# A change to a kernel

A Trainium2 kernel in Tile. Each change is traced through the code before it is run; then its result is given, and at the end why.

## The inputs

From the reference program:

~~~python
D_MODEL = 1024
BATCH = 1
SEQ = 256
DEPTH = 1
MIX_WIDTH = D_MODEL
HGRN_WIDTH = MIX_WIDTH // 2
HGRN_HEADS = 4
HGRN_HEAD_DIM = HGRN_WIDTH // HGRN_HEADS
HGRN_CHUNK = 64
POOL_WIDTH = MIX_WIDTH - HGRN_WIDTH
POOL_WINDOWS = (2, 4, 8, 16)
POOL_GROUP = POOL_WIDTH // len(POOL_WINDOWS)
IN_PROJ_WIDTH = 4 * HGRN_WIDTH + POOL_WIDTH
N_MEM = 256
XATTN_HEADS = 4
XATTN_HEAD_DIM = D_MODEL // XATTN_HEADS
N_EXPERTS = 32
TOP_K = 4
D_EXPERT = D_MODEL
SWIGLU_LIMIT = 7.0
SWIGLU_ALPHA = 1.702
MOE_BLOCK = 256
DEEPNORM_ALPHA = (2.0 * DEPTH) ** 0.25
DEEPNORM_BETA = (8.0 * DEPTH) ** -0.25
LN_EPS = 1e-5
RMS_EPS = 1e-6
kernel_name = "hgrn2_pool_memxattn_moe_deepnorm"
_drawn_inputs = setup_inputs
def setup_inputs(seed: int = 0) -> dict:
    key = jax.random.key(seed)
    ks = jax.random.split(key, 24)
    f32 = jnp.float32
    nrm = lambda k, shape, s: jax.random.normal(k, shape, f32) * s
    L, D, E, F = DEPTH, D_MODEL, N_EXPERTS, D_EXPERT
    return {
        "x": nrm(ks[0], (BATCH, SEQ, D), 1.0),
        "mem": nrm(ks[1], (BATCH, N_MEM, D), 1.0),
        "w_in": nrm(ks[2], (L, D, IN_PROJ_WIDTH), D ** -0.5),
        "lb_logits": nrm(ks[3], (L + 1, HGRN_WIDTH), 1.0),
        "hgrn_norm_w": 1.0 + nrm(ks[4], (L, HGRN_WIDTH), 0.02),
        "w_pool": nrm(ks[5], (L, len(POOL_WINDOWS), POOL_GROUP, POOL_GROUP), POOL_GROUP ** -0.5),
        "pool_scale": 1.0 + nrm(ks[6], (L, POOL_WIDTH), 0.1),
        "w_out": nrm(ks[7], (L, MIX_WIDTH, D), MIX_WIDTH ** -0.5 * DEEPNORM_BETA),
        "ln1_w": 1.0 + nrm(ks[8], (L, D), 0.02),
        "ln1_b": nrm(ks[9], (L, D), 0.02),
        "w_xq": nrm(ks[10], (L, D, D), D ** -0.5),
        "w_xk": nrm(ks[11], (L, D, D), D ** -0.5),
        "w_xv": nrm(ks[12], (L, D, D), D ** -0.5 * DEEPNORM_BETA),
        "w_xo": nrm(ks[13], (L, D, D), D ** -0.5 * DEEPNORM_BETA),
        "ln2_w": 1.0 + nrm(ks[14], (L, D), 0.02),
        "ln2_b": nrm(ks[15], (L, D), 0.02),
        "w_router": nrm(ks[16], (L, D, E), D ** -0.5),
        "b_router": nrm(ks[17], (L, E), 0.01),
        "w1": nrm(ks[18], (L, E, D, 2 * F), D ** -0.5),
        "b1": nrm(ks[19], (L, E, 2 * F), 0.02),
        "w2": nrm(ks[20], (L, E, F, D), F ** -0.5 * DEEPNORM_BETA),
        "b2": nrm(ks[21], (L, E, D), 0.02),
        "ln3_w": 1.0 + nrm(ks[22], (L, D), 0.02),
        "ln3_b": nrm(ks[23], (L, D), 0.02),
    }
def setup_inputs(seed=0):
    import zlib
    import numpy as np
    out = dict(_drawn_inputs(seed))
    spreads = {}
    factors = {'hgrn_norm_w': 3.66,
     'b_router': 3.906,
     'b1': 8.0,
     'b2': 6.47,
     'ln3_w': 2.827,
     'ln3_b': 2.91}
    for name, (base, spread) in spreads.items():
        noise = np.random.default_rng([zlib.crc32(name.encode()), seed]).standard_normal(out[name].shape)
        drawn = base * np.exp(spread * noise) if base else spread * noise
        out[name] = __import__('jax').numpy.asarray(drawn.astype(out[name].dtype))
    for name, factor in factors.items():
        out[name] = (out[name] * factor).astype(out[name].dtype)
    return out
~~~

## The kernel

This version passes the check below. Parts that the changes do not touch are left out, as marked.

~~~python
from contextlib import ExitStack
import concourse.bass as bass
import concourse.tile as tile
from concourse import mybir
from concourse._compat import with_exitstack
F32 = mybir.dt.float32
F32R = mybir.dt.float32r
BF16 = mybir.dt.bfloat16
I32 = mybir.dt.int32
U32 = mybir.dt.uint32
AF = mybir.ActivationFunctionType
ALU = mybir.AluOpType
AX = mybir.AxisListType
T, D, HD = 256, 1024, 128
NE, FE, CAP = 32, 1024, 64
XH = 4
ALPHA = 2.0 ** 0.25
# ... lines 18 to 89 stand in the diff
        return self
    def __call__(self, *args, **kwargs):
        return self
    def __getitem__(self, item):
        return self
    def __enter__(self):
        return self
# ... lines 97 to 107 stand in the diff
         b_router, w1, b1, w2, b2, ln3_w, ln3_b, out):
    nc = tc.nc
    V, S, G, PE = nc.vector, nc.scalar, nc.gpsimd, nc.tensor
    cst = ctx.enter_context(tc.tile_pool(name="cst", bufs=1))
    sm = ctx.enter_context(tc.tile_pool(name="sm", bufs=2))
    pe_pool = ctx.enter_context(tc.tile_pool(name="pick", bufs=1))
    pp = ctx.enter_context(tc.tile_pool(name="psum", bufs=8, space=bass.MemoryType.PSUM))
    count, box = [0], {"last_load": Blank()}
    def bank(shape=(128, 512)):
        count[0] += 1
        full = pp.tile([128, 512], F32, name=f"ps{count[0]}", tag="ps")
        if tuple(shape) == (128, 512):
            return full
        if len(shape) == 3:
            return full.rearrange("p (a b) -> p a b", a=shape[1])
        return full[: shape[0], : shape[1]]
    def dma(src):
        return lambda t: nc.sync.dma_start(out=t, in_=src)
    def wide(w, c0, c1, k0, k1):
        return w[0].rearrange("(k p) n -> p k n", p=128)[:, k0:k1, c0:c1]
    def last_w2(src):
        def go(t):
            box["last_load"] = nc.sync.dma_start(out=t, in_=src)
        return go
    def ln_src(w, b):
        def go(t):
            nc.sync.dma_start(out=t[:, 0, :], in_=w[0:1, :].to_broadcast([128, D]))
            nc.sync.dma_start(out=t[:, 1, :], in_=b[0:1, :].to_broadcast([128, D]))
        return go
    def halves(src):
        def go(t):
            n = t.shape[1] // 2
# ... lines 140 to 156 stand in the diff
            for n in range(4):
                r0 = row + 32 * (n % 2)
                nc.sync.dma_start(out=t[r0:r0 + 32, n // 2, :], in_=b1[0, :, 512 * n:512 * n + 512])
    def last_xv(src):
        def go(t):
            dma(src)(t)
            small_matrices()
        return go
    def last_f(src):
        def go(t):
            halves(src)(t)
            small_vectors()
        return go
    ring.load("x", [128, 2, D], halves(x[0].rearrange("(c p) d -> p c d", p=128)))
    ring.load("mem", [128, 2, D], dma(mem[0].rearrange("(c p) d -> p c d", p=128)))
    blocks = ("q", "f", "i", "g", "p", "xq0", "xq1")
    for b, name in enumerate(blocks[:5]):
        for j in range(2):
            src = wide(w_in, 512 * b, 512 * b + 512, 4 * j, 4 * j + 4)
            ring.load((name, j), [128, 4, 512], (dma if name != "f" else halves if j == 0 else last_f)(src))
    for name, w in (("xk", w_xk), ("xv", w_xv), ("out", w_out), ("xo", w_xo)):
        for j in range(4):
            src = wide(w, 0, D, 2 * j, 2 * j + 2)
            ring.load((name, j), [128, 2, D], last_xv(src) if (name, j) == ("xv", 3) else dma(src))
    for b in range(2):
        for j in range(2):
            ring.load((f"xq{b}", j), [128, 4, 512], dma(wide(w_xq, 512 * b, 512 * b + 512, 4 * j, 4 * j + 4)))
    ring.load("wpl", [128, 4, 128], dma(w_pool[0].rearrange("g c d -> c g d")))
# ... lines 185 to 197 stand in the diff
    xt = ring.take("x")
    ones = cst.tile([128, 128], BF16, name="ones")
    G.memset(ones, 1.0)
    mt_ = ring.get([128, 2048], I32)
    mf_ = mt_.bitcast(F32)
    tiny = mt_[:, 256:512].rearrange("p (l t) -> p l t", t=32)
# ... lines 204 to 206 left out
    G.iota(idx, pattern=[[1, 128]], base=0, channel_multiplier=0)
    pidx = cst.tile([128, 1], I32, name="pidx")
    G.iota(pidx, pattern=[[0, 1]], base=0, channel_multiplier=1)
    full = mf_[:, 1664:1792]
    V.tensor_copy(out=full, in_=idx)
    fidx = cst.tile([128, CAP + 1], F32, name="fidx")
    V.tensor_copy(out=fidx, in_=full[:, :CAP + 1])
    fp = cst.tile([128, 1], F32, name="fp")
    V.tensor_copy(out=fp, in_=pidx)
    ident = cst.tile([128, 128], F32, name="ident")
    V.tensor_scalar(out=ident, in0=full, scalar1=fp, scalar2=None, op0=ALU.is_equal)
    one1 = ident[0:1, 0:1].to_broadcast([1, 128])
    mhalf = cst.tile([128, 4], F32, name="mhalf")
    G.memset(mhalf, -0.5)
    slot1 = fidx[:, 1:CAP + 1]
    upper = cst.tile([128, 128], BF16, name="upper")
    def warm(n):
        ps = bank((128, 128))
        for _ in range(n):
            tc.keep_in_program_order(PE.matmul(ps, ones, ones, start=True, stop=True))
    def pow_half(o, i, n):
        G.tensor_tensor(out=o, in0=i, in1=mhalf[:, :n], op=ALU.pow)
    def level_mask(dst, l, src, cols, n):
        same, half = mt_[:, 768:768 + n], mt_[:, 1024:1024 + n]
        V.tensor_scalar(out=same, in0=src, scalar1=l, scalar2=None, op0=ALU.logical_shift_right)
        V.tensor_scalar(out=same, in0=same, scalar1=1, scalar2=None, op0=ALU.is_equal)
        V.tensor_scalar(out=half, in0=cols, scalar1=l, scalar2=1, op0=ALU.logical_shift_right, op1=ALU.bitwise_and)
        V.tensor_tensor(out=dst, in0=same, in1=half, op=ALU.mult)
# ... lines 235 to 246 left out
    class Operand:
        def __init__(self, parts, tiles=None):
            self.parts, self.tiles = parts, tiles or parts
        def __getitem__(self, item):
            return Operand([p[item] for p in self.parts])
        def put(self):
            ring.put(*self.tiles)
    class Halves:
        def __init__(self, shape):
            self.shape, self.half = shape, [None, None]
        def __getitem__(self, b):
            if self.half[b] is None:
                t = ring.get([128, 2] + self.shape, F32R)
                self.half[b] = Operand([t[:, 0], t[:, 1]], [t])
            return self.half[b]
        def put(self, *which):
            for b in which or (0, 1):
                self.half[b].put()
    class Features(Halves):
        def __init__(self):
            super().__init__([4, T])
        def __getitem__(self, item):
# ... lines 269 to 271 left out
            if isinstance(k, slice):
                b, k = k.start // 4, slice(k.start % 4, k.start % 4 + k.stop - k.start)
# ... lines 274 to 276 left out
    def product(ps, lhs, rhs, start, stop):
        a, b = lhs.parts, rhs.parts
        PE.matmul(ps, a[0], b[0], start=start, stop=False)
        PE.matmul(ps, a[0], b[1], start=False, stop=False)
        PE.matmul(ps, a[1], b[0], start=False, stop=stop)
    def in_order(ins):
        return tc.keep_in_program_order(ins)
    def store(dst, ps, pin=False):
        i = S.copy(out=dst.parts[0], in_=ps)
        if pin:
            in_order(i)
        i = V.tensor_tensor(out=dst.parts[1], in0=ps, in1=dst.parts[0].bitcast(F32), op=ALU.subtract)
        if pin:
            in_order(i)
    ready = {}
    follows = {}
    for seq in (["f", "q"], ["i", "g", "p", "xk", "xv"], ["out", "xq0", "xq1", "xo"]):
        keys = [(name, j) for name in seq for j in range(2 if name in blocks else 4)]
        for a, b in zip(keys, keys[1:]):
            follows[a] = b
    def prepare(key, pin=False):
        if key is None or key in ready:
# ... lines 299 to 305 stand in the diff
            if pin:
# ... lines 307 to 313 stand in the diff
        return ready[key]
    def projection(name, src, groups, consume, feature, phases=1):
        nt = 2 if name in blocks else 4
        kp = 8 // nt
        n = len({g[0] for g in groups})
        for ph in range(phases):
            mine = [g for g in groups if g[0] * phases // n == ph]
            ps = {}
            for j in range(nt):
                w = weight((name, j))
                for b, *_ in mine:
# ... lines 325 to 329 left out
                for i, ((b, first, last, place, cols, toks), q) in enumerate(steps):
                    k = kp * j + q
                    lhs, rhs = (w[:, q, cols], src[:, k, toks]) if feature else (src[:, k, toks], w[:, q, cols])
                    product(place(ps[b]), lhs, rhs, k == 0 and first, k == 7 and last)
                    if i % kp == kp - 1:
                        yield kp * (0.32 if feature else 0.64)
                if ph == phases - 1:
                    ready.pop((name, j)).put()
            for b in sorted(ps):
                consume(b, ps[b])
    def feature_major(name, src, consume):
        nf = 4 if name in blocks else 8
        groups = [(h // 2, h % 2 == 0, h % 2 == 1, (lambda h: lambda ps: ps[:, 256 * (h % 2):256 * (h % 2) + 256])(h),
                   slice(128 * h, 128 * h + 128), slice(0, T)) for h in range(nf)]
        return projection(name, src, groups, consume, True)
    def token_major(name, src, consume, phases=1):
        nn = 1 if name in blocks else 2
        groups = [(nn * c + n, True, True, lambda ps: ps, slice(512 * n, 512 * n + 512), slice(128 * c, 128 * c + 128))
                  for c in range(2) for n in range(nn)]
        return projection(name, src, groups, lambda i, ps: consume(i // nn, i % nn, ps), False, phases)
    def run(gen):
        for _ in gen:
            pass
    side, finished = [], set()
    def fill(us):
        while us > 0 and side:
            try:
                us -= next(side[0][1])
            except StopIteration:
                finished.add(side.pop(0)[0])
    def finish(name):
        while name not in finished:
            fill(0.01)
    def transposed(src, dst, c, pin=False):
        for j in range(2):
            ps = bank((128, 4, 128))
            for k in range(4):
                PE.transpose(ps[:, k, :], src[:, c, 128 * (4 * j + k):128 * (4 * j + k) + 128], ident)
            store(dst[:, 4 * j:4 * j + 4, 128 * c:128 * c + 128], ps, pin)
            yield 0.4
    xT = Features()
    warm(26)
    run(transposed(xt, xT, 0, True))
    rest = transposed(xt, xT, 1, True)
# ... lines 374 to 376 left out
    warm(12)
    prepare(("f", 1), True)
    with tc.issue_after(box["split"].ins):
        constants()
    vecT = cst.tile([128, 32], F32, name="vecT")
    lb = cst.tile([128, 4], F32, name="lb")
# ... lines 383 to 389 stand in the diff
        V.tensor_tensor(out=lmx, in0=vecT[:, 0:4], in1=vecT[:, 4:8], op=ALU.max)
        for r in range(2):
            V.tensor_tensor(out=le[:, r, :], in0=vecT[:, 4 * r:4 * r + 4], in1=lmx, op=ALU.subtract)
        S.activation(out=le, in_=le, func=AF.Exp)
        lsum = sm.tile([128, 4], F32, name="lsum")
        V.tensor_tensor(out=lsum, in0=le[:, 0, :], in1=le[:, 1, :], op=ALU.add)
# ... lines 396 to 398 left out
    kq = ring.get([128, 2, 4, T])
    ks, qp = kq[:, 0], kq[:, 1]
    raw = ring.get([128, 2, 4, T])
# ... lines 402 to 412 left out
    def take_q(a, ps):
        z = ps.rearrange("p (h t) -> p h t", h=2)
        S.copy(out=qr[:, 2 * a:2 * a + 2, :], in_=z)
# ... lines 416 to 418 left out
    sc = ring.get([128, 2, 4, 2, 128])
    scT = sc[:, 0]
    val = sc[:, 1].rearrange("p a b c -> p (a b c)").rearrange("p (c v) -> p c v", c=2)
    fb = ring.get([128, 2, 1024])
    gate = fb[:, 1].rearrange("p (c v) -> p c v", c=2)
    G.memset(scT, 0.0)
    mixT = Features()
    def take_gate(c, n, ps):
        S.activation(out=gate[:, c, :], in_=ps, func=AF.Sigmoid)
        V.tensor_tensor(out=gate[:, c, :], in0=gate[:, c, :], in1=ps, op=ALU.mult)
    def values():
        yield from token_major("i", xT, lambda c, n, ps: S.copy(out=val[:, c, :], in_=ps))
# ... lines 431 to 496 left out
        ps = bank((128, 4, 128))
# ... lines 498 to 506 left out
        ps = bank((128, 4, 128))
# ... lines 508 to 524 left out
        ps = small_scores(a, ks, qr)
# ... lines 526 to 556 left out
    ps = bank((128, 4, 128))
    for h in range(4):
        PE.matmul(ps[:, h, :], ks[:, h, 0:128], qp[:, h, 128:256], start=True, stop=True)
    S.copy(out=sxT, in_=ps)
# ... lines 561 to 565 left out
    for c in range(2):
        ps = bank((128, 4, 128))
# ... lines 568 to 578 left out
        ops.append((ps, rr))
    for c, (ps, rr) in enumerate(ops):
        for h in range(4):
            vv = slice(128 * h, 128 * h + 128)
            V.scalar_tensor_tensor(out=rec[:, c, vv], in0=ps[:, h, :], scalar=rr[:, h:h + 1], in1=gate[:, c, vv],
                                   op0=ALU.mult, op1=ALU.mult)
    fill(9)
    for a in range(2):
        ps = bank((128, 4, 128))
        for h in range(2):
            for c in range(2):
                hh = 2 * a + h
                PE.transpose(ps[:, 2 * h + c, :], rec[:, c, 128 * hh:128 * hh + 128], ident)
        for h in range(2):
            hh = 2 * a + h
            store_scaled(mixT[:, hh, :], ps[:, 2 * h:2 * h + 2, :].rearrange("p a b -> p (a b)"), vecT[:, 8 + hh:9 + hh])
    fill(2)
    finish("xk")
    fill(9)
    ring.put(mt_, kq, sc, fb, sx)
    def add_residual(dst, src, c, n, ps, st):
        nn = slice(512 * n, 512 * n + 512)
# ... lines 601 to 611 left out
        mean, rd = scale
        in_order(V.scalar_tensor_tensor(out=dst, in0=src, scalar=mean, in1=w, op0=ALU.subtract, op1=ALU.mult))
        V.scalar_tensor_tensor(out=dst, in0=dst, scalar=rd, in1=b, op0=ALU.mult, op1=ALU.add)
    def center(r, c, st):
        mean, rd = scale_of(st)
# ... lines 617 to 625 stand in the diff
            else:
                in_order(S.activation(out=dst[:, q, :], in_=ps[:, q, :], func=AF.Identity, scale=w, bias=b))
    def sublayer(name, src, res, norm, flip, early=None, gap=None, first=None):
        st = [sm.tile([128, 2, 6], F32, name="st") for _ in range(2)]
        w = {}
# ... lines 631 to 634 left out
        ps = [[bank(), bank()], [bank(), bank()]]
        for j in range(2):
# ... lines 637 to 640 left out
            ready.pop((name, j)).put()
            if first:
                first(j)
        src.put(0)
# ... lines 645 to 654 left out
        for j in range(2, 4):
            ready.pop((name, j)).put()
# ... lines 657 to 661 left out
        src.put(1)
# ... lines 663 to 689 left out
        S.copy(out=b1s, in_=raw)
# ... lines 691 to 696 left out
        ps = bank((128, 2, 256))
# ... lines 698 to 712 left out
    def attend_out(c, a):
        pt = bank((128, 4, 128))
# ... lines 715 to 719 left out
        ps = bank((128, 2, 256))
# ... lines 721 to 761 left out
        ps = bank((128, NE))
        in_order(PE.matmul(ps, one1, brow, start=True, stop=False))
# ... lines 764 to 768 left out
        in_order(V.max(out=mx, in_=ps))
        mi = sm.tile([128, 8], U32, name="mi")
        in_order(V.max_index(out=mi, in_max=mx, in_values=ps))
        oh = pe_pool.tile([128, 4, NE], F32, name="oh", tag="pT", bufs=2)
        in_order(V.tensor_tensor(out=oh, in0=fidx[:, :NE].unsqueeze(1).to_broadcast([128, 4, NE]),
                                 in1=mi[:, 0:4].unsqueeze(2).to_broadcast([128, 4, NE]), op=ALU.is_equal))
# ... lines 775 to 777 left out
    def rank(c):
        rk = bank((128, NE))
        in_order(PE.matmul(rk, upper, selb[:, c, :], start=True, stop=c == 0))
        if c == 1:
            in_order(PE.matmul(rk, ones, selb[:, 0, :], start=False, stop=True))
        in_order(V.scalar_tensor_tensor(out=rm[:, c, :], in0=rk, scalar=1.0, in1=selb[:, c, :], op0=ALU.add,
                                        op1=ALU.mult))
# ... lines 785 to 795 left out
    def b2_src(t):
        for row, half, src in ((0, 0, b2[0]), (NE, 0, ln2_b), (64, 0, ln2_w), (96, 0, ln3_w), (96, 1, ln3_b)):
            nc.sync.dma_start(out=t[row:row + src.shape[0], half, :], in_=src)
    ring.load("b2", [128, 2, D], b2_src)
    def bias(ps, n, bias_of, start=True):
        in_order(PE.matmul(ps, bias_of(n), b1s[:, n // 2], start=start, stop=False))
    def biased(bias_of):
        ps = [bank() for _ in range(4)]
# ... lines 804 to 806 left out
    def selector(parts):
        sel = pe_pool.tile([128, 2, 2, CAP], F32R, name="sel", tag="sel")
        a, b = [p.unsqueeze(3).to_broadcast([128, 2, 2, CAP]) for p in parts]
        in_order(V.tensor_tensor(out=sel, in0=a, in1=b, op=ALU.add))
        return lambda n: sel[:, n % 2].rearrange("p s m -> p (s m)")
    def static_bias(i):
        rows = ident.rearrange("p (r q e) -> p r q e", r=2, q=2)
        return selector([rows[:, r, :, 2 * i:2 * i + 2] for r in range(2)])
    def flip_z(c):
        if c == 0:
            box["x2T"] = ring.get([128, 8, T])
        x2T = box["x2T"]
# ... lines 819 to 825 stand in the diff
        warm(16)
        lg.append(logits(0))
    sublayer("xo", oT, xt, center, flip_z, early=first_logits, gap=lambda: choose(0, lg[0]),
             first=later_heads)
    z2 = xt
    warm(24)
    def overflow():
        cps = bank((128, NE))
        for c in range(2):
            in_order(PE.matmul(cps, ones, selb[:, c, :], start=c == 0, stop=c == 1))
        cmax = cst.tile([128, 1], F32, name="cmax")
        in_order(V.reduce_max(out=cmax, in_=cps, axis=AX.X))
        in_order(V.tensor_scalar(out=cmax, in0=cmax, scalar1=float(CAP), scalar2=float(NP), op0=ALU.is_gt, op1=ALU.mult))
        trips = cst.tile([128, 1], I32, name="trips")
        in_order(V.tensor_copy(out=trips, in_=cmax))
        return trips
    def add_to_sum(yacc, scratch):
        b2t = box["b2t"] = ring.take("b2")
# ... lines 844 to 847 left out
        ps = bank((NE, 256))
        for c in range(2):
            in_order(PE.transpose(ps[:, 128 * c:128 * c + 128], gsel[:, c, :], ident))
        in_order(S.copy(out=gT[0:NE], in_=ps.rearrange("p (c t) -> p c t", c=2)))
        for n in range(2):
            nn = slice(512 * n, 512 * n + 512)
            wps = bank()
            in_order(PE.matmul(wps, alphas[64:65, :], b2t[64:65, 0, nn], start=True, stop=True))
            for c in range(2):
                ps = bank()
                in_order(PE.matmul(ps, gT[0:NE + 1, c, :], b2t[0:NE + 1, 0, nn], start=True, stop=True))
                in_order(V.tensor_tensor(out=yacc[:, c, nn], in0=yacc[:, c, nn], in1=ps, op=ALU.add))
                in_order(V.tensor_tensor(out=scratch[:, nn], in0=z2[:, c, nn], in1=wps, op=ALU.mult))
                in_order(V.tensor_tensor(out=yacc[:, c, nn], in0=yacc[:, c, nn], in1=scratch[:, nn], op=ALU.add))
    def last_vectors():
        b2t = box["b2t"]
        box["wb3"] = wb3 = ring.get([128, 2, D])
        for j in range(2):
            for n in range(2):
                nn = slice(512 * n, 512 * n + 512)
                ps = bank()
                in_order(PE.matmul(ps, ident[96:97, 96:97].to_broadcast([1, 128]), b2t[96:97, j, nn], start=True, stop=True))
                in_order(S.copy(out=wb3[:, j, nn], in_=ps))
        ring.put(b2t)
    xg = pe_pool.tile([128, 8, 128], F32, name="xg", tag="xg")
    def slots():
        return pe_pool.tile([128, 2, 2, CAP], F32, name="p1", tag="p1")
    def place(p1, c, rcol, base):
        return in_order(V.tensor_tensor(out=p1[:, c], in0=base.unsqueeze(1).to_broadcast([128, 2, CAP]),
                        in1=rcol.unsqueeze(2).to_broadcast([128, 2, CAP]), op=ALU.is_equal))
    def weigh(p1, gcol):
        ps = bank((128, 264))
        for c in range(2):
            in_order(PE.transpose(ps[:, 128 * c:128 * c + 128], p1[:, c].rearrange("p e s -> p (e s)"), ident))
        for c in range(2):
            in_order(PE.matmul(ps[:, 256:258], p1[:, c].rearrange("p e s -> p (e s)"), gcol[:, c, :], start=c == 0, stop=c == 1))
        pT = pe_pool.tile([128, 256], F32R, name="pT", tag="pT", bufs=2)
        gate = pe_pool.tile([128, 1], F32, name="gate", tag="gate", bufs=2)
        in_order(S.copy(out=pT, in_=ps[:, 0:256]))
        for s in range(2):
            in_order(S.copy(out=gate[CAP * s:CAP * s + CAP, :], in_=ps[CAP * s:CAP * s + CAP, 256 + s:257 + s]))
        return pT, gate
    def gather(ps, p1, c, banks=(0, 1)):
# ... lines 891 to 897 stand in the diff
                scaled(xg[:, 4 * j:4 * j + 4, :], ps[j], 4 * j, j == 1)
    def placed(rcol, base):
        p1 = slots()
        for c in range(2):
            place(p1, c, rcol[:, c, :], base)
        return p1
    def gathered(p1):
# ... lines 905 to 913 stand in the diff
                aside()
            for n in range(4):
# ... lines 916 to 922 stand in the diff
        halves = [slice(512 * n, 512 * n + 512) for n in range(2)]
        for n, nn in enumerate(halves):
            in_order(V.tensor_scalar(out=hb[:, 0, nn], in0=ps[n], scalar1=LIMIT, scalar2=None, op0=ALU.min))
            in_order(V.tensor_scalar(out=hb[:, 1, nn], in0=ps[2 + n], scalar1=LIMIT, scalar2=-LIMIT, op0=ALU.min, op1=ALU.max))
        yield
        for nn in halves:
            in_order(V.scalar_tensor_tensor(out=hb[:, 1, nn], in0=hb[:, 1, nn], scalar=1.0, in1=hb[:, 0, nn],
                                   op0=ALU.add, op1=ALU.mult))
# ... lines 931 to 963 stand in the diff
        yacc = box["yacc"]
        ps = bank((128, nn.stop - nn.start))
        for r in range(2):
            in_order(PE.matmul(ps, pT[:, 128 * c:128 * c + 128], yt[:, r, nn], start=r == 0, stop=r == 1))
        if first:
            in_order(V.tensor_copy(out=yacc[:, c, nn], in_=ps))
            return
        in_order(V.tensor_tensor(out=yacc[:, c, nn], in0=yacc[:, c, nn], in1=ps, op=ALU.add))
    def combine_all(pT, first=False):
        for c in range(2):
            for n in range(2):
                combine(pT, c, slice(512 * n, 512 * n + 512), first)
    def static_cols(i):
        return rm[:, :, 2 * i:2 * i + 2]
# ... lines 978 to 988 stand in the diff
    p1 = slots()
    gps = [bank((128, 4, 128)) for _ in range(2)]
    place(p1, 0, static_cols(0)[:, 0, :], slot1)
    choose(1, lg[1])
    gather(gps, p1, 0, (0,))
    rank(1)
    gather(gps, p1, 0, (1,))
    hps = [bank() for _ in range(4)]
    sel = static_bias(0)
    last_place = place(p1, 1, static_cols(0)[:, 1, :], slot1)
    gather(gps, p1, 1)
# ... lines 1000 to 1002 left out
    hb, picked = [None, None], {}
    trips = overflow()
    def first_aside():
        picked[0] = static_weigh(0, p1)
        box["p1"] = placed(static_cols(1), slot1)
# ... lines 1008 to 1021 stand in the diff
        if n == 1:
            flip_activations(hb[0])
        activate = swiglu(hps, hb[n % 2])
# ... lines 1025 to 1035 stand in the diff
            combine_all(picked.pop(n - 1)[0], n == 1)
        if n == 8:
            add_to_sum(yacc, hb[n % 2][:, 1])
        if n == 10:
            last_vectors()
        if n < NP - 1:
            picked[n + 1] = static_weigh(n + 1, p1)
            biased_banks = biased(sel)
        if n == 0:
            run(activate)
    wb3, (pT, gate), hb2 = box["wb3"], picked[NP - 1], hb[(NP - 1) % 2]
    hb = hb[0]
    st = [cst.tile([128, 3, 6], F32, name=f"st{c}") for c in range(2)]
    def settle(col, n):
        for c in range(2):
            combine(pT, c, slice(col, col + n))
            in_order(V.bn_stats(out=st[c][:, {0: 0, 512: 1, 896: 2}[col], :], in_=yacc[:, c, col:col + n]))
    waiting = None
    for col, n, k0, m in LAST:
        if k0 == 0:
# ... lines 1056 to 1063 stand in the diff
            weighted(ps, gate, slice(col, col + n))
            waiting = (col, n)
    settle(*waiting)
    fin = ring.get([128, 2, D])
    def final_norm():
        mv = sm.tile([128, 2, 2], F32, name="mv2")
# ... lines 1070 to 1072 left out
        in_order(V.tensor_scalar(out=rs[:, 0, :], in0=mv[:, :, 1], scalar1=LN_EPS, scalar2=None, op0=ALU.add))
        pow_half(rs[:, 1, :], rs[:, 0, :], 2)
        scale = [(mv[:, c, 0:1], rs[:, 1, c:c + 1]) for c in range(2)]
        for c, n in ((0, 0), (0, 1), (1, 0), (1, 1)):
            nn = slice(512 * n, 512 * n + 512)
# ... lines 1078 to 1080 left out
    with tc.issue_after(box["last_load"].ins):
        n_trips = nc.values_load(trips[0:1, 0:1], min_val=0, max_val=NP)
    cnt_e = cst.tile([128, 2], F32, name="cnt_e")
    V.tensor_copy(out=cnt_e, in_=fidx[:, 0:2])
    with tc.For_i(0, n_trips, 1) as it:
        work = ring.get([128, 2048])
# ... lines 1087 to 1090 left out
        low, tmp, base = work[:, 72:73], work[:, 96:128], work[:, 128:128 + CAP]
# ... lines 1092 to 1097 left out
            for q in range(2):
                for h in range(2):
                    V.tensor_scalar(out=low, in0=cnt_e[:, s:s + 1], scalar1=float(NE * (2 * h + q)), scalar2=None, op0=ALU.add)
                    V.tensor_tensor(out=bsel[:, h, q, s:s + 1], in0=low, in1=fp, op=ALU.is_equal)
        for r in range(1, T // CAP):
            V.tensor_scalar(out=base, in0=slot1, scalar1=float(CAP * r), scalar2=None, op0=ALU.add)
# ... lines 1104 to 1124 stand in the diff
        for c in range(2):
            for j, (lo, hi) in enumerate(((0, 512), (512, 896), (896, D))):
                V.bn_stats(out=st[c][:, j, :], in_=yacc[:, c, lo:hi])
        final_norm()
_INS = ["x", "mem", "w_in", "lb_logits", "hgrn_norm_w", "w_pool", "pool_scale", "w_out", "ln1_w", "ln1_b", "w_xq",
        "w_xk", "w_xv", "w_xo", "ln2_w", "ln2_b", "w_router", "b_router", "w1", "b1", "w2", "b2", "ln3_w", "ln3_b"]
_OUTS = [((1, 256, 1024), "float32")]
def kernel(**inputs):
    import numpy as _np
    import concourse.bacc as _bacc
    import concourse.tile as _tile
# ... lines 1136 to 1138 left out
    arrays, args = {}, []
    for name in _INS:
        a = _np.ascontiguousarray(inputs[name])
        arrays[f"in_{name}_dram"] = a
        args.append(nc.dram_tensor(f"in_{name}_dram", a.shape, _mybir.dt.from_np(a.dtype), kind="ExternalInput").ap())
    for i, (shape, dtype) in enumerate(_OUTS):
        dt = _mybir.dt.from_np(_np.dtype(dtype))
        args.append(nc.dram_tensor(f"out_{i}_dram", shape, dt, kind="ExternalOutput").ap())
    with _tile.TileContext(nc) as tc:
        decoder_layer(tc, *args)
    r = _run(nc, [arrays], core_ids=[0])
    return r.results[0]["out_0_dram"]
~~~

## The check

Each version is built for the chip and then run in the instruction-level simulator with its race detector on. The run must end, and the outputs must be finite and agree with the reference within bounds. A version can fail by a data race, a semaphore race, a deadlock, NaN or inf, wrong values, a read of memory that it has not written, or a refusal by the build. The simulator fills memory that was never written with NaN and refuses most reads of bytes that still belong to an earlier tile. Tile gives a tile its slot at its first write; tiles of one tag take their slots in the order in which the code first writes them, while other ready work may be reordered; a deadlock over slots is found when the kernel is built.

## Change 1, to the kernel above

~~~diff
--- before.py
+++ after.py
@@ -18,72 +18,147 @@
 LN_EPS, RMS_EPS = 1e-5, 1e-6
 LIMIT, SW_ALPHA = 7.0, 1.702
 WINDOWS = (2, 4, 8, 16)
-SLOTS = 24
-W2_ROWS = (2, 4)
+BUFFERS, SINGLES = 11, 2
+HALF = 2048
+Q1, Q2 = 2, 4
 LAST = ((0, 512, 0, 4), (0, 512, 4, 2), (0, 512, 6, 2), (512, 384, 0, 4), (512, 384, 4, 2), (512, 384, 6, 2),
         (896, 128, 0, 4), (896, 128, 4, 4))
+class Slots:
+    def __init__(self):
+        self.free = [f"b{i}" for i in range(BUFFERS)]
+        self.single = [f"s{i}" for i in range(SINGLES)]
+        self.open = {}
+    def copy(self):
+        new = Slots()
+        new.free, new.single = list(self.free), list(self.single)
+        new.open = {k: (kind, list(used)) for k, (kind, used) in self.open.items()}
+        return new
+    def alloc(self, units, kind):
+        if units == 1:
+            for tag, (k, used) in self.open.items():
+                if k == kind and not all(used):
+                    half = used.index(False)
+                    used[half] = True
+                    return tag, half
+            if self.single:
+                return self.single.pop(0), None
+        if not self.free:
+            return None
+        tag = self.free.pop(0)
+        if units == 2:
+            return tag, None
+        self.open[tag] = (kind, [True, False])
+        return tag, 0
+    def release(self, place):
+        tag, half = place
+        if half is None:
+            (self.single if tag[0] == "s" else self.free).append(tag)
+            return
+        used = self.open[tag][1]
+        used[half] = False
+        if not any(used):
+            del self.open[tag]
+            self.free.append(tag)
 class Ring:
-    def __init__(self, make, n, schedule=None):
-        self.make, self.n, self.schedule = make, n, schedule
-        self.free = [f"r{i}" for i in range(n)]
+    def __init__(self, make, schedule=None):
+        self.make, self.schedule = make, schedule
+        self.slots, self.base = Slots(), {}
         self.held, self.queue, self.done = {}, {}, {}
-        self.time, self.made, self.issued = 0, 0, 0
-        self.begin, self.end, self.wanted = {}, {}, []
-    def _tick(self):
-        if self.schedule is not None:
-            while self.issued < len(self.schedule) and self.schedule[self.issued][0] <= self.time:
-                key = self.schedule[self.issued][1]
-                shape, src = self.queue.pop(key)
-                t = self._slot(shape)
-                src(t)
-                self.done[key] = t
-                self.issued += 1
+        self.time, self.issued = 0, 0
+        self.events, self.tiles = [], []
+    def _tick(self, event):
+        if self.schedule is None:
+            self.events.append(event)
+            return
+        while self.issued < len(self.schedule) and self.schedule[self.issued][0] <= self.time:
+            key = self.schedule[self.issued][1]
+            shape, src = self.queue.pop(key)
+            t = self._tile(shape, F32)
+            src(t)
+            self.done[key] = t
+            self.issued += 1
         self.time += 1
-        return self.time - 1
-    def _slot(self, shape, dtype=F32):
-        self.made += 1
-        if self.schedule is None:
-            return self.make(shape, dtype, None, None)
-        tag = self.free.pop(0)
-        t = self.make(shape, dtype, f"ring{self.made}", tag)
-        self.held[id(t)] = (t, tag)
+    @staticmethod
+    def units(shape):
+        n = 1
+        for m in shape[1:]:
+            n *= m
+        return -(-n // HALF)
+    def _tile(self, shape, dtype):
+        place = self.slots.alloc(self.units(shape), dtype == F32R)
+        tag, half = place
+        if not half:
+            n = HALF if tag[0] == "s" else 2 * HALF
+            self.base[tag] = self.make([128, n], F32R if dtype == F32R else F32, tag)
+        n = 1
+        for m in shape[1:]:
+            n *= m
+        t = self.base[tag][:, HALF * (half or 0):HALF * (half or 0) + n]
+        if dtype == I32:
+            t = t.bitcast(I32)
+        if len(shape) > 2:
+            names = "abcd"[:len(shape) - 1]
+            t = t.rearrange(f"p ({' '.join(names)}) -> p {' '.join(names)}", **dict(zip(names[1:], shape[2:])))
+        self.held[id(t)] = (t, place)
+        return t
+    def _note(self, t):
+        self.tiles.append(t)
         return t
     def get(self, shape, dtype=F32, fill=None):
-        now = self._tick()
-        t = self._slot(shape, dtype)
-        if fill and self.schedule is not None:
+        if self.schedule is None:
+            t = self._note(Blank())
+            self._tick(("get", id(t), self.units(shape), dtype == F32R))
+            return t
+        self._tick(None)
+        t = self._note(self._tile(shape, dtype))
+        if fill:
             fill(t)
-        self.begin[id(t)] = (now, t)
         return t
     def put(self, *tiles):
         for t in tiles:
-            self.end[id(t)] = self._tick()
+            self._tick(("put", id(t)))
             if self.schedule is not None:
-                self.free.append(self.held.pop(id(t))[1])
+                self.slots.release(self.held.pop(id(t))[1])
     def load(self, key, shape, src):
         self.queue[key] = (shape, src)
     def take(self, key):
-        now = self._tick()
-        if self.schedule is not None:
-            return self.done.pop(key)
-        self.queue.pop(key)
-        t = self._slot(None)
-        self.wanted.append((now, key, t))
-        return t
+        if self.schedule is None:
+            t = self._note(Blank())
+            self._tick(("take", id(t), self.units(self.queue.pop(key)[0]), key))
+            return t
+        self._tick(None)
+        return self._note(self.done.pop(key))
     def plan(self):
         assert not self.queue, self.queue
-        used = [0] * (self.time + 1)
-        for now, t in list(self.begin.values()) + [(n, t) for n, _, t in self.wanted]:
-            for i in range(now, self.end.get(id(t), self.time) + 1):
-                used[i] += 1
-        assert max(used) <= self.n, max(used)
-        out, last = [], 0
-        for now, key, _ in self.wanted:
-            while now > last and used[now - 1] < self.n:
-                now -= 1
-                used[now] += 1
-            out.append((now, key))
-            last = now
+        events = self.events
+        takes = [(i, e) for i, e in enumerate(events) if e[0] == "take"]
+        def goes(slots, place, i, end):
+            slots, place = slots.copy(), dict(place)
+            for e in events[i:end]:
+                if e[0] == "get":
+                    place[e[1]] = slots.alloc(e[2], e[3])
+                    if place[e[1]] is None:
+                        return False
+                elif e[0] == "put":
+                    slots.release(place.pop(e[1]))
+            return True
+        slots, place, out, n = Slots(), {}, [], 0
+        for i, e in enumerate(events):
+            while n < len(takes) and (i == 0 or events[i - 1][0] == "put" or takes[n][0] == i):
+                end, load = takes[n]
+                trial = slots.copy()
+                at = trial.alloc(load[2], False)
+                if at is None or not goes(trial, {**place, load[1]: at}, i, end):
+                    assert end > i, (load, slots.free, slots.open)
+                    break
+                slots, place[load[1]] = trial, at
+                out.append((i, load[3]))
+                n += 1
+            if e[0] == "get":
+                place[e[1]] = slots.alloc(e[2], e[3])
+                assert place[e[1]], e
+            elif e[0] == "put":
+                slots.release(place.pop(e[1]))
         return out
 class Blank:
     def __getattr__(self, name):
@@ -97,11 +172,14 @@
     def __exit__(self, *exc):
         return False
 def decoder_layer(tc, *args):
-    dry = Ring(lambda *a: Blank(), SLOTS)
+    dry = Ring(None)
     emit(Blank(), dry, *[Blank() for _ in args])
     with tc.tile_pool(name="ring", bufs=1) as rp:
-        ring = Ring(lambda shape, dtype, name, tag: rp.tile(shape, dtype, name=name, tag=tag), SLOTS, dry.plan())
-        emit(tc, ring, *args)
+        count = [0]
+        def make(shape, dtype, tag):
+            count[0] += 1
+            return rp.tile(shape, dtype, name=f"ring{count[0]}", tag=tag)
+        emit(tc, Ring(make, dry.plan()), *args)
 @with_exitstack
 def emit(ctx: ExitStack, tc: tile.TileContext, ring, x, mem, w_in, lb_logits, hgrn_norm_w, w_pool,
          pool_scale, w_out, ln1_w, ln1_b, w_xq, w_xk, w_xv, w_xo, ln2_w, ln2_b, w_router,
@@ -140,17 +218,20 @@
             for j in range(2):
                 nc.sync.dma_start(out=t[:, n * j:n * j + n], in_=src[:, n * j:n * j + n])
         return go
-    vec = pe_pool.tile([32, 128], F32, name="vec", tag="p1")
+    vec = pe_pool.tile([16, 128], F32, name="vec", tag="p1")
+    vec2 = pe_pool.tile([8, 256], F32, name="vec2", tag="sel")
     def small_vectors():
         row = 0
-        for v, n in ((lb_logits, 8), (hgrn_norm_w, 4), (pool_scale, 4), (ln2_w, 8), (ln2_b, 8)):
+        for v, n in ((lb_logits, 8), (hgrn_norm_w, 4), (pool_scale, 4)):
             nc.sync.dma_start(out=vec[row:row + n, :], in_=v.rearrange("r (h p) -> (r h) p", p=128))
             row += n
+        for row, v in ((0, ln2_w), (4, ln2_b)):
+            nc.sync.dma_start(out=vec2[row:row + 4, :], in_=v.rearrange("r (h x) -> (r h) x", x=256))
     wr = pe_pool.tile([128, 8, NE], F32, name="wr", tag="xg")
     brow = cst.tile([1, NE], F32, name="brow")
     b1s = cst.tile([128, 2, 512], F32R, name="b1s")
     def small_matrices():
-        nc.sync.dma_start(out=wr, in_=w_router[0].rearrange("(k p) e -> p k e", p=128))
+        nc.sync.dma_start(out=wr.rearrange("p (k q) e -> p k (q e)", q=Q1), in_=w_router[0].rearrange("(k p q) e -> p k (q e)", p=128, q=Q1))
         nc.sync.dma_start(out=brow, in_=b_router)
     def b1_src(t):
         for row in range(0, 128, 64):
@@ -185,13 +266,25 @@
     ring.load("ln1", [128, 2, D], ln_src(ln1_w, ln1_b))
     ring.load("b1", [128, 2, 512], b1_src)
     NP = NE // 2
+    def w1_src(e, k):
+        return w1[0, e, 256 * k:256 * k + 256, :].rearrange("(p q) n -> p q n", q=Q1)
+    def both(i, k):
+        def go(t):
+            for s in range(2):
+                nc.sync.dma_start(out=t[:, s, :], in_=w1_src(2 * i + s, k // Q1)[:, k % Q1, :])
+        return go
+    def whole(src):
+        return lambda t: nc.sync.dma_start(out=t, in_=src)
+    for k in range(8):
+        ring.load(("w1", 0, k), [128, 2, 2 * FE], both(0, k))
     for e in range(NE):
-        for k in range(8):
-            ring.load(("w1", e // 2, k, e % 2), [128, 2 * FE], dma(w1[0, e, 128 * k:128 * k + 128, :]))
-        down_src = w2[0, e].rearrange("(j p r) n -> p j r n", p=128, r=W2_ROWS[e // 2 == NP - 1])
+        if e > 1:
+            for k in range(8 // Q1):
+                ring.load(("w1", e // 2, k, e % 2), [128, 2 * Q1 * FE], whole(w1_src(e, k).rearrange("p q n -> p (q n)")))
+        down_src = w2[0, e].rearrange("(j p r) n -> p j r n", p=128, r=Q2)
         if e // 2 < NP - 1:
-            for j in range(4):
-                ring.load(("w2", e // 2, j, e % 2), [128, 2, D], dma(down_src[:, j]))
+            for j in range(8 // Q2):
+                ring.load(("w2", e // 2, j, e % 2), [128, Q2 * D], whole(down_src[:, j].rearrange("p r n -> p (r n)")))
         else:
             for c0, n, k, m in LAST:
                 ring.load(("w2l", c0, k, e % 2), [128, m, n], last_w2(down_src[:, k // 4, k % 4:k % 4 + m, c0:c0 + n]))
@@ -299,7 +392,8 @@
             return
         t = ring.take(key)
         shape = [128, 4, 512] if key[0] in blocks else [128, 2, D]
-        hi, lo = ring.get(shape, F32R), ring.get(shape, F32R)
+        parts = ring.get([128, 2] + shape[1:], F32R)
+        hi, lo = parts[:, 0], parts[:, 1]
         for k in range(shape[1]):
             i = S.copy(out=hi[:, k], in_=t[:, k])
             j = V.tensor_tensor(out=lo[:, k], in0=t[:, k], in1=hi[:, k].bitcast(F32), op=ALU.subtract)
@@ -307,7 +401,7 @@
                 in_order(i)
                 box["split"] = in_order(j)
         ring.put(t)
-        ready[key] = Operand([hi, lo])
+        ready[key] = Operand([hi, lo], [parts])
     def weight(key):
         prepare(key)
         prepare(follows.get(key))
@@ -383,7 +477,9 @@
     om = cst.tile([128, 4], F32, name="om")
     def lower_bound():
         vps = bank((128, 32))
-        in_order(PE.transpose(vps, vec, ident[:32, :32]))
+        in_order(PE.transpose(vps[:, 0:16], vec, ident[:16, :16]))
+        for q in range(Q1):
+            in_order(PE.transpose(vps[:, 16 + 8 * q:24 + 8 * q], vec2[:, q::Q1], ident[:8, :8]))
         V.tensor_copy(out=vecT, in_=vps)
         lmx = sm.tile([128, 4], F32, name="lmx")
         le = sm.tile([128, 2, 4], F32, name="le")
@@ -617,9 +713,13 @@
         for n in range(2):
             nn = slice(512 * n, 512 * n + 512)
             V.tensor_scalar(out=r[:, c, nn], in0=r[:, c, nn], scalar1=mean, scalar2=rd, op0=ALU.subtract, op1=ALU.mult)
+    def features(k):
+        first = 128 * Q1 * (k // Q1) + k % Q1
+        return slice(first, first + 127 * Q1 + 1, Q1)
     def scaled(dst, ps, k, vector):
         for q in range(4):
-            w, b = vecT[:, 16 + k + q:17 + k + q], vecT[:, 24 + k + q:25 + k + q]
+            col = 16 + 8 * (q % Q1) + (k + q) // Q1
+            w, b = vecT[:, col:col + 1], vecT[:, col + 4:col + 5]
             if vector:
                 in_order(V.tensor_scalar(out=dst[:, q, :], in0=ps[:, q, :], scalar1=w, scalar2=b, op0=ALU.mult,
                                          op1=ALU.add))
@@ -819,7 +919,7 @@
         for j in range(2):
             ps = bank((128, 4, 128))
             for k in range(4):
-                in_order(PE.transpose(ps[:, k, :], xt[:, c, 128 * (4 * j + k):128 * (4 * j + k) + 128], ident))
+                in_order(PE.transpose(ps[:, k, :], xt[:, c, features(4 * j + k)], ident))
             scaled(x2T[:, 4 * j:4 * j + 4, 128 * c:128 * c + 128], ps, 4 * j, c == 1 and j == 1)
     lg = []
     def first_logits():
@@ -891,7 +991,7 @@
         for j in banks:
             for k in range(4):
                 kk = 4 * j + k
-                in_order(PE.matmul(ps[j][:, k, :], z2[:, c, 128 * kk:128 * kk + 128],
+                in_order(PE.matmul(ps[j][:, k, :], z2[:, c, features(kk)],
                                    p1[:, c].rearrange("p e s -> p (e s)"),
                                    start=c == 0 and k == 0, stop=c == 1 and k == 3))
             if c == 1:
@@ -905,9 +1005,8 @@
         ps = [bank((128, 4, 128)) for _ in range(2)]
         for c in range(2):
             gather(ps, p1, c)
-    def up(ps, w1t, release, late=None, aside=None):
-        for k in range(8):
-            wt = [w1t(k, s) for s in range(2)]
+    def up(ps, w1t, late=None, aside=None):
+        for k, (wt, used) in enumerate(w1t):
             if k == 2 and late:
                 for n in range(4):
                     bias(ps[n], n, late, False)
@@ -916,7 +1015,7 @@
                 for s in range(2):
                     in_order(PE.matmul(ps[n][CAP * s:CAP * s + CAP, :], xg[:, k, CAP * s:CAP * s + CAP],
                               wt[s][:, 512 * n:512 * n + 512], start=k == 0 and late is not None, stop=k == 7))
-            release(wt)
+            ring.put(*used)
     def activations(hb):
         return hb[:, 0].rearrange("p (k s) -> p k s", k=8)
     def swiglu(ps, hb):
@@ -931,33 +1030,31 @@
             in_order(S.activation(out=hb[:, 0, nn], in_=hb[:, 0, nn], func=AF.Sigmoid, scale=SW_ALPHA))
         for nn in halves:
             in_order(V.tensor_tensor(out=hb[:, 1, nn], in0=hb[:, 1, nn], in1=hb[:, 0, nn], op=ALU.mult))
-    def flip_activations(hb, rows=W2_ROWS[0]):
+    def flip_activations(hb):
         aT = activations(hb)
         for j in range(2):
             pt = bank((128, 4, 128))
             for k in range(4):
                 kk = 4 * j + k
-                r0 = 128 * (kk - kk % rows) + kk % rows
-                in_order(PE.transpose(pt[:, k, :], hb[:, 1, r0:r0 + 127 * rows + 1:rows], ident))
+                r0 = 128 * (kk - kk % Q2) + kk % Q2
+                in_order(PE.transpose(pt[:, k, :], hb[:, 1, r0:r0 + 127 * Q2 + 1:Q2], ident))
             in_order(S.copy(out=aT[:, 4 * j:4 * j + 4, :], in_=pt))
-    def down_step(ps, aT, wt, q, k, nn):
+    def down_step(ps, aT, wt, k, nn):
         for s in range(2):
-            in_order(PE.matmul(ps[CAP * s:CAP * s + CAP, :], aT[:, k, CAP * s:CAP * s + CAP], wt[s][:, q, nn],
+            in_order(PE.matmul(ps[CAP * s:CAP * s + CAP, :], aT[:, k, CAP * s:CAP * s + CAP], wt[s][:, nn],
                       start=k == 0, stop=k == 7))
     def weighted(ps, gate, nn):
         n = nn.stop - nn.start
         in_order(S.activation(out=yt[:, 0, nn], in_=ps[:, :n], func=AF.Copy, scale=gate))
         in_order(V.scalar_tensor_tensor(out=yt[:, 1, nn], in0=ps[:, :n], scalar=gate, in1=yt[:, 0, nn].bitcast(F32), op0=ALU.mult,
                                         op1=ALU.subtract))
-    def down(hb, w2t, release, gate):
+    def down(hb, w2t, gate):
         aT = activations(hb)
         ps = [bank() for _ in range(2)]
-        for j in range(4):
-            wt = [w2t(j, s) for s in range(2)]
-            for q in range(2):
-                for n in range(2):
-                    down_step(ps[n], aT, wt, q, 2 * j + q, slice(512 * n, 512 * n + 512))
-            release(wt)
+        for k, (wt, used) in enumerate(w2t):
+            for n in range(2):
+                down_step(ps[n], aT, wt, k, slice(512 * n, 512 * n + 512))
+            ring.put(*used)
         for n in range(2):
             weighted(ps[n], gate, slice(512 * n, 512 * n + 512))
     def combine(pT, c, nn, first=False):
@@ -978,11 +1075,21 @@
     def static_weigh(i, p1):
         return weigh(p1, gsel[:, :, 2 * i:2 * i + 2])
     def take_w1(i):
-        return lambda k, s: ring.take(("w1", i, k, s))
+        for k in range(8):
+            if i == 0:
+                t = ring.take(("w1", 0, k))
+                yield [t[:, s] for s in range(2)], [t]
+                continue
+            if k % Q1 == 0:
+                pair = [ring.take(("w1", i, k // Q1, s)) for s in range(2)]
+            at = 2 * FE * (k % Q1)
+            yield [t[:, at:at + 2 * FE] for t in pair], pair if k % Q1 == Q1 - 1 else []
     def take_w2(i):
-        return lambda j, s: ring.take(("w2", i, j, s))
-    def release(wt):
-        ring.put(*wt)
+        for k in range(8):
+            if k % Q2 == 0:
+                pair = [ring.take(("w2", i, k // Q2, s)) for s in range(2)]
+            at = D * (k % Q2)
+            yield [t[:, at:at + D] for t in pair], pair if k % Q2 == Q2 - 1 else []
     rank(0)
     lg.append(logits(1))
     ring.put(box["x2T"])
@@ -1008,14 +1115,14 @@
         box["sel"] = static_bias(1)
     for n in range(NP):
         if n == 0:
-            up(hps, take_w1(0), release, sel, first_aside)
+            up(hps, take_w1(0), sel, first_aside)
             p1, sel = box["p1"], box["sel"]
             yt = ring.get([128, 2, D], F32R)
         else:
             if n < NP - 1:
                 p1 = placed(static_cols(n + 1), slot1)
                 sel = static_bias(n + 1)
-            up(biased_banks, take_w1(n), release)
+            up(biased_banks, take_w1(n))
             hps = biased_banks
         if n < 2:
             hb[n] = ring.get([128, 2, FE])
@@ -1025,11 +1132,11 @@
         next(activate)
         if n > 0:
             run(activate)
-            down(hb[(n - 1) % 2], take_w2(n - 1), release, picked[n - 1][1])
+            down(hb[(n - 1) % 2], take_w2(n - 1), picked[n - 1][1])
         if n < NP - 1:
             gathered(p1)
         if n > 0:
-            flip_activations(hb[n % 2], W2_ROWS[n == NP - 1])
+            flip_activations(hb[n % 2])
         if n == 1:
             box["yacc"] = yacc = ring.get([128, 2, D])
         if n > 0:
@@ -1056,8 +1163,8 @@
             ps = bank()
         wt = [ring.take(("w2l", col, k0, s)) for s in range(2)]
         for q in range(m):
-            down_step(ps[:, :n], activations(hb2), wt, q, k0 + q, slice(0, n))
-        release(wt)
+            down_step(ps[:, :n], activations(hb2), [t[:, q] for t in wt], k0 + q, slice(0, n))
+        ring.put(*wt)
         if waiting and k0 == 0:
             settle(*waiting)
         if k0 + m == 8:
@@ -1104,21 +1211,31 @@
             p1 = placed(rc, base)
             gathered(p1)
             pT, gate = weigh(p1, gc)
-            def load1(k, s):
-                def fill(t):
-                    src = w1[0].rearrange("(i s) d n -> i s d n", s=2)[bass.ds(it, 1), s, 128 * k:128 * k + 128, :]
-                    nc.sync.dma_start(out=t, in_=src.rearrange("o p n -> p (o n)"))
-                return ring.get([128, 2 * FE], fill=fill)
-            def load2(j, s):
-                def fill(t):
-                    src = w2[0].rearrange("(i s) d n -> i s d n", s=2)[bass.ds(it, 1), s, 256 * j:256 * j + 256, :]
-                    nc.sync.dma_start(out=t, in_=src.rearrange("o (p r) n -> p (o r) n", r=2))
-                return ring.get([128, 2, D], fill=fill)
+            def load1():
+                for k in range(8):
+                    wt = []
+                    for s in range(2):
+                        def fill(t):
+                            src = w1[0].rearrange("(i s) d n -> i s d n", s=2)[bass.ds(it, 1), s]
+                            src = src[:, 256 * (k // Q1):256 * (k // Q1) + 256, :].rearrange("o (p q) n -> p (o q) n", q=Q1)
+                            nc.sync.dma_start(out=t, in_=src[:, k % Q1, :])
+                        wt.append(ring.get([128, 2 * FE], fill=fill))
+                    yield wt, wt
+            def load2():
+                for k in range(8):
+                    wt = []
+                    for s in range(2):
+                        def fill(t):
+                            src = w2[0].rearrange("(i s) d n -> i s d n", s=2)[bass.ds(it, 1), s]
+                            src = src[:, 512 * (k // Q2):512 * (k // Q2) + 512, :].rearrange("o (p r) n -> p (o r) n", r=Q2)
+                            nc.sync.dma_start(out=t, in_=src[:, k % Q2, :])
+                        wt.append(ring.get([128, D], fill=fill))
+                    yield wt, wt
             hps = biased(selector([bsel[:, h] for h in range(2)]))
-            up(hps, load1, release)
+            up(hps, load1())
             run(swiglu(hps, hb))
             flip_activations(hb)
-            down(hb, load2, release, gate)
+            down(hb, load2(), gate)
             combine_all(pT)
         V.tensor_scalar(out=cnt_e, in0=cnt_e, scalar1=2.0, scalar2=None, op0=ALU.add)
         ring.put(work)
~~~

### Trace

1. Hunks, in order.
- `Slots`/`Ring`: 24 tags of 8 KiB become `b0..b10` (4096 fp32, split into halves) and `s0`, `s1` (2048); `plan` is rewritten.
- `decoder_layer`: `make` calls `rp.tile(..., tag=tag)` in the pool with `bufs=1`.
- `vec` shrinks to [16,128]; new `vec2` [8,256] on tag `sel`; `wr` rows are interleaved by `Q1`.
- w1 and w2 loads become 4096-wide tiles; the `w2l` loads keep their shapes.
- `prepare`: `hi` and `lo` share one `parts` tile.
- `lower_bound`: three transposes into `vps`.
- `features`, `scaled`, `flip_z`, `gather`: stride-2 feature order.
- `up`, `down`, `down_step`, `take_w1`, `take_w2`: generators that yield slices and tiles to release.
- `flip_activations`: stride `Q2` = 4 always.
- `load1`, `load2` in the `For_i`: one-unit tiles, one per k and s.

2. Does the space grow? The ring held 24 × 8192 = 196608 B and now holds 11 × 16384 + 2 × 8192 = 196608 B. `vec2` is 256 × 4 = 1024 B, and `sel` is 2·2·64·4 = 1024 B, so tag `sel` keeps its size. The total is unchanged.

3. Is the contraction order over D consistent? `features(0)` = 0:255:2, `features(3)` = 257:512:2, `features(7)` = 769:1024:2. Partition p of chunk k is feature 256(k//2) + 2p + k%2. `w1_src` uses `"(p q) n -> p q n"` on rows 256k.., giving row 256k + 2p + q. `both(0, k)` picks `k // Q1` and `k % Q1`. `take_w1` slices `at = 2 * FE * (k % Q1)`, 0 or 2048 of 4096. `wr` uses `"(k p q) e"` with destination index 2k + q. All four name the same row, and `load1` repeats it.

4. Do the norm vectors follow? `vec2` row h (0–3 weight, 4–7 bias) holds features 256h + x; `vec2[:, q::Q1]` transposed puts feature 256h + 2p + q in column 16 + 8q + h. `scaled` receives k = 0 or 4, so `q % Q1` equals the chunk parity. Chunk 0 gives columns 16/20, chunk 3 gives 25/29, chunk 7 gives 16 + 8 + 3 = 27/31. These match. Columns 0:16, 16:24 and 24:32 of `vps` are all written before `tensor_copy(out=vecT, in_=vps)`. The Trainium skill, "PSUM — Partial Sum Buffer", states that `first_mm` clears bits and not data, so packed transposes keep their results. `vec2` is written in `small_vectors` and read in `lower_bound`, long before the first `sel`.

5. Is the order over F consistent? With `Q2` = 4, kk = 0 gives r0 = 0, kk = 5 gives r0 = 513, kk = 7 gives 515:1024:4. `down_src` row is 512j + 4p + r, and `take_w2` slices `D * (k % Q2)`. `load2` and the `w2l` index `k // 4, k % 4` agree. `used` is the pair at k = 3, 7 for w2 and at odd k for w1, after the last matmul that reads it. The values would be right.

6. When does `_tile` create a tile? The line is `if not half:`, true for `None` and also for 0. `alloc` returns half 0 in two ways: on opening a buffer (`return tag, 0`), and on reuse, through `half = used.index(False)` for an open tag whose state is `[False, True]`. In the second case `self.base[tag] = self.make(...)` creates a second tile on a tag with one slot while half 1 is still held as a view of the older tile. The new tile gets the slot at its first write, which needs the older tile's release, and that release follows every access to the older tile, the later reads of half 1 included.

7. Does the state `[False, True]` occur? At event 0 `plan` issues loads in take order: `x` → `s0`, `("f",0)` → `s1`, `("f",1)` → `b0` half 0, the next load → `b0` half 1. `prepare(("f",1))` ends with `ring.put(t)`, leaving `b0` at `[False, True]`. The loop over `self.open` precedes singles and free buffers, so the next one-unit load or get of kind False lands on `b0` half 0. The faulty path is therefore taken early, and again whenever half 0 is put first. In this instance half 1 is probably a staged weight consumed soon, which costs only a delay.

8. When does the delay become a cycle? It does when half 1 is read after something that depends on the new half 0. One-unit tiles of kind False with long lives include `mt_`, `kq`, `raw`, `sc`, `fb`, `x2T`, `hb[0]`, `hb[1]`, `yacc`, `b2t`, `wb3`, `fin` and `work`. They share buffers with short-lived weight loads, because loads use kind False too. Cases:
- `mt_`, `kq`, `sc` or `fb` in half 1: all are held until `ring.put(mt_, kq, sc, fb, sx)`. Meanwhile the i, g, p and xk loads cycle through holes. If `val` in `sc` or `gate` in `fb` sits in half 1 and an `i` or `g` weight takes the recycled half 0, the load waits for the release of a tile whose writes need that weight.
- `b2t` in half 0 and `wb3` in half 1: `wb3` is got while `b2t` is held, then `ring.put(b2t)` opens half 0. A `w2l` load takes it and waits for `wb3`, which is read in the final norm, after `settle`, which needs that `w2l` tile.
- `hb[1]`, `yacc`, `wb3` or `fin` in half 1 with half 0 vacant: any `w2l` load, or any `load1`/`load2` get in the `For_i`, makes a new tile there. It waits on a tile still accessed by `down_step`, `combine` or `final_norm` downstream of it, except that the `For_i` no longer accesses `hb[1]`.
Many `get` and `put` calls stand in left-out lines, so the exact halves cannot be formed.

9. Does anything prevent these pairings? `goes` checks only that `alloc` returns a place; it never compares the lifetimes of the two halves. `release` frees a tag only when both halves are empty. Nothing in `alloc` steers long-lived tiles to half 0. With more than ten such tiles and dozens of one-unit loads, one bad pairing suffices.

10. Other failures of the new ring. Reusing half 1 rewrites a slice of the same tile, which dependency tracking orders against earlier readers. The asserts in `plan` could stop the build if halves fragment. In the expert phase `hb` ×2, `yacc`, `yt`, `b2t` and `wb3` occupy at most six buffers, leaving five for pairs of two-unit tiles. In the mixer phase each `parts` needs a whole buffer and several are held at once, which is tighter, but `goes` holds loads back for exactly these gets up to each load's take.

11. Weighing. Index order, PSUM packing and space close in steps 2–5. The fault is `if not half:`, which certainly places a second tile on a single-slot tag with a live half. A slot cycle follows for any pairing in step 8 whose held half is still accessed downstream of the new tile, independent of schedule, and would be found at build time, before any run-time fault. An assert in `plan` is a lesser possibility. A pass needs that no remaining access to the half beside a recycled half 0 depends on the new tile. The forecast is a deadlock over ring slots.

Verdict before the run: it deadlocks (chance of passing: 17 in 100).

### Result

The version deadlocked.

~~~text
DeadlockException: Deadlock detected!
Tile ring45_1506 (needed by I-1507, InstDMACopy from kernel.py::212) is waiting for a slot of tag 'b7' of pool 'ring' (bufs=1); all of that tag's slots are held by ring10_110.
Tile ring47_1512 (needed by I-1513, InstDMACopy from kernel.py::240) is waiting for a slot of tag 'b1' of pool 'ring' (bufs=1); all of that tag's slots are held by ring17_490.
Tile ring36_1278 (needed by I-1281, InstTensorScalarPtr from kernel.py::551) is waiting for a slot of tag 'b2' of pool 'ring' (bufs=1); all of that tag's slots are held by ring21_592.
Tile ring42_1462 (needed by I-1463, InstDMACopy from kernel.py::203) is waiting for a slot of tag 'b6' of pool 'ring' (bufs=1); all of that tag's slots are held by ring32_1119.
Tile ring56_1858 (needed by I-1859, InstDMACopy from kernel.py::274) is waiting for a slot of tag 'b0' of pool 'ring' (bufs=1); all of that tag's slots are held by ring46_1509.
Tile ring40_1424 (needed by I-1425, InstTensorCopy from kernel.py::378) is waiting for a slot of tag 'b5' of pool 'ring' (bufs=1); all of that tag's slots are held by ring28_962.
Tile ring44_1494 (needed by I-1495, InstTensorCopy from kernel.py::398) is waiting for a slot of tag 'b10' of pool 'ring' (bufs=1); all of that tag's slots are held by ring41_1429.
If the tiles on a line above must be live at the same time, raise bufs= for their tag or give some of them another tag.
  line 1264, in kernel: with _tile.TileContext(nc) as tc:
~~~

## Trying a fix

Step 6 found this: recycled half 0 makes another tile. The message shows the resulting slot waits: `ring45_1506` for `b7`, held by `ring10_110`; `ring47_1512` for `b1`, held by `ring17_490`. A repair must make one tile per opening, at this shared line, and reuse it for recycled halves.

~~~diff
--- before.py
+++ after.py
@@ -88,5 +88,5 @@
         place = self.slots.alloc(self.units(shape), dtype == F32R)
         tag, half = place
-        if not half:
+        if half is None or not all(self.slots.open[tag][1]):
             n = HALF if tag[0] == "s" else 2 * HALF
             self.base[tag] = self.make([128, n], F32R if dtype == F32R else F32, tag)
~~~

A newly opened buffer stands at `[True, False]`, a recycled half at `[True, True]`, so only opening makes a tile. Its successor then comes after both halves are put, and slot waits point backwards in program order. `plan` and the space total stay as they were. The remaining risks are an access after a put in a left-out line, a half of an outer tile rewritten inside `For_i`, and a value fault that the deadlock hid. Chance of passing: 82 in 100.

The patched version passed the check.

The pass confirms that the test in `_tile` was the fault. It does not show which listed waits form the cycle, or that `b7` and `b1` were recycled halves. The patch cures the fault for the check and gives up no part of the change; the patched version was not run on a chip. "only opening makes a tile" is false: a whole slot makes one too. "A repair must" overstates: never recycling half 0 while half 1 is held would also avoid the second tile, provided that `plan` still finds a place for every tile.

## Why change 1 failed

The message shows new tiles waiting for the one slot of a tag that an older tile holds. That the release follows every access through either half comes from how Tile releases a tile, not from the message. The message names waiters and holders but not the cycle, so some of its lines are likely only stalls behind it. The 24-tag ring did not split slots: a tag returned to `free` only after `put` of its sole tile.

On a chip. The build stops while the instructions are being ordered, so no program exists and nothing reaches a chip.

The trace in hindsight. Step 6 decided it, and it holds. One pairing in step 8 cannot occur: every `w2l` tile is taken before `fin = ring.get([128, 2, D])`, so no `w2l` load can wait on `fin`. Step 7 assumed the take order `x`, `("f",0)`, `("f",1)`, partly in left-out lines. Step 5 places the w1 releases at odd k and the w2 releases at k = 3 and 7; that does not hold for pair 0 of w1 or for `load1` and `load2`, which give their tiles up at every k, still after the last matmul that reads them. The pairings in step 8 were guesses; the message gives ring names, tags and the waiting instructions with their source lines, but not which view sat in half 1, and it confirms none of them. The result settles the doubt about the asserts in step 10: the build reached scheduling, so no assert in `plan` fired, and the patched version keeps `plan` unchanged. Its pass also agrees with the index checks of steps 3–5 and the equal space of step 2, in the simulator only.

To carry over. When an allocator hands out halves of a tile on a `bufs=1` tag, check that a new tile is made only when both halves are vacant, or that no remaining access to the held half depends on the new tile. A test such as `if not half:` treats index 0 like `None` and must be traced through the state where half 0 is free and half 1 is held.
